# A change to a kernel

A Trainium2 kernel in raw Bass for eight cores. Each change is traced through the code before it is run; then its result is given, and at the end why.

## The inputs

From the reference program:

~~~python
D_MODEL = 1024
BATCH = 1
SEQ = 1024
DEPTH = 1
HG_HEADS = 4
HG_DK = 128
HG_DV = 128
HG_W = HG_HEADS * HG_DK
HG_VW = HG_HEADS * HG_DV
HG_CHUNK = 64
SB_HEADS = 8
SB_DH = 64
SB_W = SB_HEADS * SB_DH
DA_HEADS = 4
DA_DH = 64
DA_DV = 2 * DA_DH
DA_QK = DA_HEADS * 2 * DA_DH
DA_W = DA_HEADS * DA_DV
REL_BUCKETS = 32
REL_MAX_DIST = 128
D_FF = 2816
CONV_W = 3
Q_BLOCK = 128
N_BRANCH = 3
RMS_EPS = 1e-6
IN_SPLITS = (HG_W, HG_W, HG_VW, HG_VW,
             SB_W, SB_W, SB_W,
             DA_QK, DA_QK, DA_W,
             N_BRANCH * D_MODEL)
IN_WIDTH = sum(IN_SPLITS)
kernel_name = 'hybrid_hgrn2_stickbreak_diffattn_block'
_drawn_inputs = setup_inputs
def setup_inputs(seed: int = 0) -> dict:
    key = jax.random.key(seed)
    ks = jax.random.split(key, 18)
    def nrm(k, shape, scale):
        return jax.random.normal(k, shape, jnp.float32) * scale
    ff2 = 2 * D_FF
    return {
        'x': nrm(ks[0], (BATCH, SEQ, D_MODEL), 1.0),
        'attn_norm_w': 1.0 + nrm(ks[1], (DEPTH, D_MODEL), 0.05),
        'w_in': nrm(ks[2], (DEPTH, D_MODEL, IN_WIDTH), D_MODEL ** -0.5),
        'hgrn_lower_bounds': nrm(ks[3], (DEPTH, HG_W), 0.5),
        'hgrn_onorm_w': 1.0 + nrm(ks[4], (DEPTH, HG_DV), 0.05),
        'w_hgrn_out': nrm(ks[5], (DEPTH, HG_VW, D_MODEL), HG_VW ** -0.5),
        'w_sb_out': nrm(ks[6], (DEPTH, SB_W, D_MODEL), SB_W ** -0.5),
        'diff_lambda': nrm(ks[7], (DEPTH, 4, DA_DH), 0.1),
        'diff_onorm_w': 1.0 + nrm(ks[8], (DEPTH, DA_DV), 0.05),
        'w_diff_out': nrm(ks[9], (DEPTH, DA_W, D_MODEL), DA_W ** -0.5),
        'rel_bias': nrm(ks[10], (REL_BUCKETS, DA_HEADS), 0.5),
        'w_out': nrm(ks[11], (DEPTH, D_MODEL, D_MODEL), D_MODEL ** -0.5),
        'ffn_norm_w': 1.0 + nrm(ks[12], (DEPTH, D_MODEL), 0.05),
        'w_up': nrm(ks[13], (DEPTH, D_MODEL, ff2), D_MODEL ** -0.5),
        'conv_w': nrm(ks[14], (DEPTH, CONV_W, ff2), CONV_W ** -0.5),
        'conv_b': nrm(ks[15], (DEPTH, ff2), 0.01),
        'w_down': nrm(ks[16], (DEPTH, D_FF, D_MODEL), D_FF ** -0.5),
        'final_norm_w': 1.0 + nrm(ks[17], (D_MODEL,), 0.05),
    }
def setup_inputs(seed=0):
    import zlib
    import numpy as np
    out = dict(_drawn_inputs(seed))
    spreads = {}
    factors = {'hgrn_onorm_w': 3.697, 'conv_b': 8.0, 'diff_onorm_w': 3.813, 'ffn_norm_w': 3.15}
    for name, (base, spread) in spreads.items():
        noise = np.random.default_rng([zlib.crc32(name.encode()), seed]).standard_normal(out[name].shape)
        drawn = base * np.exp(spread * noise) if base else spread * noise
        out[name] = __import__('jax').numpy.asarray(drawn.astype(out[name].dtype))
    for name, factor in factors.items():
        out[name] = (out[name] * factor).astype(out[name].dtype)
    return out
~~~

## The kernel

This version passes the check below. Parts that the changes do not touch are left out, as marked.

~~~python
from contextlib import ExitStack
import math
import numpy as np
import concourse.bass as bass
from concourse import mybir
F32 = mybir.dt.float32
F32R = mybir.dt.float32r
I32 = mybir.dt.int32
ALU = mybir.AluOpType
ACT = mybir.ActivationFunctionType
AX = mybir.AxisListType
CORES = 8
P = 128
S = 1024
D = 1024
KT = D // P
HALF = 512
NT = S // P
HALO = 2
NQ = P + HALO
OWN = slice(HALO, NQ)
HEADS = 4
DH = 64
BT = 512 // P
LEVELS = 7
STEPS = LEVELS + 1
FT = 2816 // P
DOWN_LAG = 3
EPS = 1e-6
NEG = -1e30
CAUSAL = 3 * NEG
EXP_CAP = 40.0
QK_SCALE = DH ** -0.5
HG_SCALE = P ** -0.5
LAM_INIT = 0.8 - 0.6 * math.exp(0.0)
BUCKETS, MAX_DIST = 32, 128
EXP_LN = "natural_log_exp_and_others"
CHUNK = P
CHUNKS = S // CHUNK
X_SLOTS = 5
PARTIAL = 2
ROWS_AT = 6
OWN_FIRST, OWN_BETWEEN = 3, 4
X_SLOT = (0, 1, 2, 3, 4, 1, 0, 2)
NORMS = (1, 2, 3, 0, 4, 5, 6, 7)
PAST = S - P
ASC = S + 1
DESC = 2 * P - 1
ROW = ASC + DESC
HG, SB, DA = range(3)
W_IN = {"hq": 0, "hf": 4, "hv": 8, "hg": 12, "sq": 16, "sk": 20, "sv": 24, "dq": 28, "dk": 32, "dv": 36, "gate": 40}
SLOTS, LATE_SLOTS = 4, 3
RAW_SLOTS, W_RAW, K_RAW, V_RAW, A_RAW = 9, 8, 8, 1, 4
BANKS = 4
IN_FLIGHT = 12
DMA_SCRATCH = 1024
def mlp_sequence():
    out = []
    for f in range(FT + DOWN_LAG):
        ups = [("up", (f, 0)), ("up", (f, 1))] if f < FT else []
        downs = [("down", (f - DOWN_LAG,))] if f >= DOWN_LAG else []
        out += downs + ups if f == FT - 1 else ups + downs
    return out
def make_units():
    units = [("in", W_IN["hv"] + i) for i in range(4)]
    units += [("in", W_IN[w] + i) for w in ("hq", "hg", "hf") for i in range(4)]
    units += [("in", W_IN["sv"] + i) for i in range(4)]
    units += [("in", W_IN[w] + i) for i in range(4) for w in ("sq", "sk")]
    units += [("in", W_IN[w] + i) for w in ("dv", "dk", "dq") for i in range(4)]
    units += [("in", W_IN["gate"] + i) for i in range(3 * KT)]
    units += [("branch", b, j) for b in range(3) for j in range(KT // 2)]
    units += [("out", d) for d in range(KT)]
    for kind, args in mlp_sequence():
        units.append(("up", args[0] + FT * args[1]) if kind == "up" else ("down", args[0]))
    return units
UNITS = make_units()
AT = {u: n for n, u in enumerate(UNITS)}
def own_after(q):
    units = [(kind, u) for kind in "QG" for u in range(4)]
    at = q - OWN_FIRST
    return units[at:at + 1] if 0 <= at < OWN_BETWEEN else units[OWN_BETWEEN:] if q == CHUNKS - 1 else []
def rooted(q):
    return (2, 1)[q] if q < 2 else q + 1
def normed(q):
    return NORMS.index(q) + 1
def make_groups():
    groups = []
    add = lambda kind, args, unit, parts=KT: groups.append((kind, args, AT[unit], parts))
    values = lambda b, w: [add("V", (b, g, i), ("in", W_IN[w] + 2 * g)) for g in range(2) for i in range(NT)]
    col = lambda w, u: ("in", W_IN[w] + u)
    for q in range(CHUNKS):
        for half in range(2):
            add("V", (HG, half, q), ("in", W_IN["hv"] + 2 * half), KT if q else 2 * KT)
        for kind, u in own_after(q):
            add(kind, (HG, u), col("hq" if kind == "Q" else "hg", u))
    for u in range(4):
        for h in range(2):
            add("F", (u, h), col("hf", u))
    values(SB, "sv")
    for u in range(4):
        if u == 0:
            add("Q", (SB, u), col("sq", u))
        add("K", (SB, u, 0), col("sk", u))
        if u:
            add("Q", (SB, u), col("sq", u))
        add("K", (SB, u, 1), col("sk", u))
    values(DA, "dv")
    for u in range(4):
        for h in range(2):
            add("K", (DA, u, h), col("dk", u))
    for u in range(4):
        add("Q", (DA, u), col("dq", u))
    for n in range(3 * KT):
        add("gate", (n,), col("gate", n))
    for b in range(3):
        for d in range(KT):
            add("y", (b, d), ("branch", b, d // 2), BT)
    for d in range(KT):
        add("out", (d,), ("out", d))
    for f in range(FT):
        for i in range(2):
            add("up", (f, i), ("up", f + FT * i))
    return groups
GROUPS = make_groups()
GROUP_AT = {(kind, args): g for g, (kind, args, _, _) in enumerate(GROUPS)}
def last_unit(g, part):
    kind, args, unit, parts = GROUPS[g]
    if kind == "V":
        return 2 if args[2] == NT - 1 and part == parts - 1 else 0
    if kind in ("F", "K"):
        return 1 if args[-1] == 1 and part == parts - 1 else 0
    if kind == "y":
        return 1 if args[1] % 2 == 1 and part == parts - 1 else 0
    return 1 if part == parts - 1 else 0
def used_events():
    at = {AT["down", f]: ("down_ps", f + 1) for f in range(FT)}
    for g, (_, _, unit, parts) in enumerate(GROUPS):
        for i in range(last_unit(g, parts - 1)):
            at[unit + i] = ("done", g + 1)
    return at
USED = used_events()
assert len(USED) == len(UNITS)
def is_split(n):
    kind, *args = UNITS[n]
    parts = ("hv", "hf", "sv", "sk", "dv", "dk")
    return kind == "down" or (kind == "in" and any(W_IN[w] <= args[0] < W_IN[w] + 4 for w in parts))
SPLITS = [n for n in range(len(UNITS)) if is_split(n)]
SPLIT_OF = {n: i for i, n in enumerate(SPLITS)}
LATE = SPLIT_OF[AT["down", 0]]
def before(i):
    size, first = (SLOTS, 0) if i < LATE else (LATE_SLOTS, LATE)
    return SPLITS[i - size] if i - size >= first else None
def hi_by(i):
    return "act" if i >= LATE or i < SLOTS else "pool"
def lo_by(i):
    return "dve" if i < SLOTS else "pool"
def count_to(by, engine, i):
    return sum(by(m) == engine for m in range(i + 1))
def is_plain(g):
    return GROUPS[g][0] == "V" and GROUPS[g][1][0] != SB
HI_GROUPS = [g for g, group in enumerate(GROUPS) if group[0] in "VK" and not is_plain(g)]
def make_order():
    order = []
    state = {"split": 0, "used": 0, "part": 0, "hi": 0}
    waiting, consumed = [], set()
    def parts_of(*names, together=1):
        out = []
        for first in range(0, len(names), together):
            block = names[first:first + together]
            counts = [1 if name[0] == "down" else GROUPS[GROUP_AT[name]][3] for name in block]
            for part, name in [(part, name) for part in range(counts[0]) for name in block]:
                down, parts = name[0] == "down", counts[0]
                g = None if down else GROUP_AT[name]
                steps = [("down",) + name[1] if down else ("mm", g, part)]
                state["part"] += KT if down else 1
                unit, count = (AT["down", name[1][0]], 1) if down else (GROUPS[g][2], last_unit(g, part))
                consumed.update(range(unit, unit + count))
                while state["used"] in consumed:
                    state["used"] += 1
                at = state["split"]
                if state["part"] - state["hi"] >= HI_GAP and at < len(SPLITS):
                    if state["used"] > (AT["branch", DA, KT // 2 - 1] if before(at) is None else before(at)):
                        steps.append(("hi", at))
                        waiting.append((state["part"] + (LO_LAG if at >= LATE else 0), at))
                        state["split"] += 1
                        state["hi"] = state["part"]
                while waiting and waiting[0][0] <= state["part"]:
                    steps.append(("lo", waiting.pop(0)[1]))
                if part == parts - 1 and not down:
                    steps.insert(1 if name[0] == "out" else len(steps), ("evac", g))
                out.append(steps)
        return out
    def run(parts, between=()):
        between = list(between)
        for n, steps in enumerate(parts):
            while between and between[0][0] <= n:
                order.append(between.pop(0)[1])
            order.extend(steps)
        order.extend(step for _, step in between)
    state["split"] = SLOTS
    order.extend([("sq", 0), ("xw", 0), ("add", 0), ("hi", 0), ("lo", 0), ("sq", 1), ("add", 1), ("xw", 1), ("hi", 1)])
    leaving = []
    for q in range(CHUNKS):
        blocks = [parts_of(("V", (HG, half, q))) for half in range(2)] + [parts_of((kind, (HG, u))) for kind, u in own_after(q)]
        evacs = [step for parts in blocks for steps in parts for step in steps if step[0] == "evac"]
        blocks = [[[step for step in steps if step[0] != "evac"] for steps in parts] for parts in blocks]
        if q == 0:
            run(blocks[0], [(8, ("column",)), (8, ("sum", 0))] + [(13, step) for step in (
                ("sum", 1), ("root", 1), ("column_root",), ("root", 0), ("y", 1), ("lo", 1), ("norm", 1), ("own", 1), ("hi", 2), ("sq", 2),
                ("lo", 2), ("hi", 3), ("add", 2), ("xw", 2), ("lo", 3), ("sq", 3))])
            run(blocks[1])
        elif q == 1:
            run(blocks[0], [(4, ("sum", 2)), (4, ("root", 2)), (4, ("y", 2)), (4, ("norm", 2))])
            order.extend([("add", 3), ("xw", 3)] + leaving + [("sq", 4)])
            run(blocks[1], [(5, ("sum", 3)), (5, ("root", 3)), (5, ("y", 3)), (5, ("norm", 3)), (5, ("add", 4))])
        else:
            if q + 2 < CHUNKS:
                order.append(("xw", q + 2))
# ... lines 219 to 222 left out
            order.extend(leaving)
            if q + 3 < CHUNKS:
                order.extend([("sq", q + 3), ("add", q + 3)])
            run(blocks[0], [(4, ("rows",))] * (q == ROWS_AT))
            run(blocks[1], [(6, ("sum", q + 2))] * (q + 2 < CHUNKS))
            if q == CHUNKS - 1:
                order.extend(evacs[:2])
                for parts, step in zip(blocks[2:], evacs[2:]):
                    run(parts)
                    order.append(step)
                break
            for parts in blocks[2:]:
                run(parts)
        leaving = evacs
    order.append(("wait_start",))
    order.append(("hg_gate",))
    run(parts_of(("F", (0, 0)), ("F", (0, 1))))
# ... lines 240 to 242 left out
    levels = [(24, ("hg_diag",)), (30, ("hg_prep", 0)), (34, ("hg_diag_mm",)), (38, ("hg_prep", 1))]
# ... lines 244 to 246 left out
            levels.append((46 + 7 * l, ("hg_prep", l + 2)))
    levels += [(92, ("hg_inter",)), (99, ("hg_inter_mm",)), (102, ("hg_intra_mm",)),
               (102, ("fin", HG, 0)), (110, ("fin_mm", HG)), (110, ("fin", HG, 1))]
    run(parts_of(*[("V", (SB, g, i)) for g in range(2) for i in range(NT)]),
        [(3, ("hg_state", 2)), (17, ("hg_halo", 2)), (17, ("hg_turn", 3))] + levels[:1]
        + [(27, ("hg_state", 3))] + levels[1:3] + [(37, ("hg_halo", 3))] + levels[3:])
    order.append(("sb_setup",))
    run(parts_of(("Q", (SB, 0)), ("K", (SB, 0, 0)), ("K", (SB, 0, 1))))
    for u in range(1, 4):
        run(parts_of(("K", (SB, u, 0)), ("Q", (SB, u)), ("K", (SB, u, 1))),
            [(at, ("sb", NT * (u - 1) + j)) for j, at in enumerate((2, 5, 8, 10, 16, 18, 20, 22) if u == 1 else (2, 4, 6, 9, 15, 18, 20, 22))])
    run(parts_of(*[("V", (DA, 0, i)) for i in range(NT)]),
        [(7 + 4 * j, ("sb", NT * 3 + j)) for j in range(NT + SB_TAIL)])
    run(parts_of(*[("V", (DA, 1, i)) for i in range(NT)]))
    run(parts_of(*[("K", (DA, u, h)) for u in range(4) for h in range(2)]))
    order.append(("da_load",))
    run(parts_of(*[("Q", (DA, u)) for u in range(4)]))
# ... lines 264 to 290 left out
HI_GAP = 3
DA_FIRST, DA_REST = 24, 24
LO_LAG = 8
TRI, REST, W_EXP, W_LO, PV = 2, 3, 3, 4, 5
SB_TAIL = PV
SIG_TILES = ((0, 2 * KT), (2 * KT, 3 * KT))
NZ, NE, NS, NW = 5, 2, 3, 3
C_SLOTS = 4
SILU_LAG, A_LAG, A_HI_LAG, A_LO_LAG = 1, 1, 2, 2
MASK_COLS = 5 * P + 4 * NQ
ORDER = make_order()
def make_places():
    step_at = {}
    for at, step in enumerate(ORDER):
        step_at[step] = at
    group_end = {}
    for g, (_, _, unit, parts) in enumerate(GROUPS):
        for i in range(last_unit(g, parts - 1)):
            group_end[unit + i] = step_at["mm", g, parts - 1]
    def released(n):
        if n < SLOTS:
            return max(step_at["lo", n], step_at["mm", GROUP_AT["V", (HG, n // 2, 0)], 2 * KT - 1])
        return step_at["lo", SPLIT_OF[n]] if is_split(n) else group_end[n]
    slot = 0
    free = []
    for count, at in ((RAW_SLOTS, lambda i: 0),
                      (W_RAW, lambda i: group_end[SPLITS[LATE - SLOTS + i // 2]]),
                      (K_RAW, lambda i: step_at["da_logits", HEADS - 1, 1]),
                      (V_RAW, lambda i: step_at["da_pv", HEADS - 1]),
                      (A_RAW, lambda i: step_at["evac", GROUP_AT["y", (DA, KT - 1)]])):
# ... lines 321 to 323 left out
    places, issue, last = [], [], 0
    for n in range(len(UNITS)):
        at, slot = min(free)
        free.remove((at, slot))
        last = max(last, at, step_at["norm", 1] if n == SLOTS else 0)
# ... lines 329 to 332 left out
PLACES, ISSUED_AT = make_places()
def product(eng, out, a_hi, a_lo, b_hi, b_lo, start, stop):
    eng.matmul(out, a_hi, b_hi, start=start, stop=False, skip_group_check=True)
    eng.matmul(out, a_hi, b_lo, start=False, stop=False, skip_group_check=True)
    return eng.matmul(out, a_lo, b_hi, start=False, stop=stop, skip_group_check=True)
def f32(ap):
    return ap.bitcast(F32)
def at_least(eng, sem, value):
    if value > 0:
        eng.wait_ge(sem, value)
class Sems(dict):
    def __init__(self, nc, names):
        super().__init__((name, nc.alloc_semaphore(name)) for name in names.split())
SIGNALS = """
# ... lines 347 to 359 left out
def program(nc, dram, out):
    with ExitStack() as outer:
        sem = Sems(nc, SIGNALS)
        raw_in = [nc.alloc_semaphore(f"raw_in{i}") for i in range(IN_FLIGHT)]
        x_in = [nc.alloc_semaphore(f"x_in{i}") for i in range(X_SLOTS)]
        bias_rows = nc.dram_tensor("bias_rows", [HEADS, ROW], F32).ap()
        def sb(ctx, name, shape, dt=F32):
            return ctx.enter_context(nc.sbuf_tensor(name, shape, dt))
        stay = outer
        with ExitStack() as early:
            W = sb(early, "W", [P, SLOTS, 2, KT, P], F32R)
# ... lines 371 to 384 left out
        column = small[:, 56:57]
# ... lines 386 to 389 left out
        def filler(ctx, name, columns):
            sb(ctx, name, [P, columns])
        region_a, region_b = ExitStack(), ExitStack()
        hT = sb(region_a, "hT", [P, KT, 2, S], F32R)
        with ExitStack() as plain:
            v_plain = sb(plain, "v_plain", [P, NT, 2, 4 * P])
# ... lines 396 to 398 left out
            sq = sb(start, "sq", [P, 2, KT, CHUNK])
# ... lines 400 to 475 left out
        ps = [outer.enter_context(nc.psum_tensor(f"ps{i}", [P, 2 * HALF], F32)) for i in range(4)]
        bank = lambda b: ps[b // 2][:, (b % 2) * HALF:(b % 2 + 1) * HALF]
# ... lines 478 to 481 left out
        g_of = lambda kind, *args: GROUP_AT[kind, args]
# ... lines 483 to 489 left out
        def ring(i, part):
            return W[:, i % SLOTS, part] if i < LATE else W_late[:, (i - LATE) % LATE_SLOTS, part]
        def raw_of(n):
            slot = PLACES[n]
            for tiles, count in ((raw, RAW_SLOTS), (raw_w, W_RAW), (raw_k, K_RAW), (raw_v, V_RAW), (raw_a, A_RAW)):
                if slot < count:
                    return tiles[:, slot]
                slot -= count
        def x_of(q):
            return xr[X_SLOT[q]][:]
        def x_loaded(eng, q):
            eng.wait_ge(x_in[X_SLOT[q]], 16 if q < X_SLOTS else 32)
        def raw_loaded(eng, n):
            eng.wait_ge(raw_in[n % IN_FLIGHT], 16 * (n // IN_FLIGHT + 1))
        def split_wait(eng, i):
            engine = lo_by(i)
            eng.wait_ge(s[f"lo_{engine}"], count_to(lo_by, engine, i))
        def out_wait(eng, g):
            count = sum(is_plain(n) == is_plain(g) for n in range(g + 1))
            eng.wait_ge(s["values_out" if is_plain(g) else "evacuated"], count)
        def used_wait(eng, n):
            signal, count = USED[n]
            eng.wait_ge(s[signal], count)
        def make_hi(eng, i):
            raw_loaded(eng, SPLITS[i])
            if i >= LATE and before(i) is None:
                eng.wait_ge(s["m_sum"], 2 * KT)
            if before(i) is not None:
                used_wait(eng, before(i))
        def hi_wait(eng, i):
            engine = hi_by(i)
            eng.wait_ge(s[f"hi_{engine}"], count_to(hi_by, engine, i))
        def fin_tiles(b):
            if b == HG:
                return hg_o, tmp[:, 0:HEADS], by_head(logf[:, 0:HEADS * NQ])
            return da_o[:], by_head(lg[:, 0, 0:HEADS * NQ]), by_head(lg[:, 1, 0:HEADS * NQ])
        @block.sync
        def _(sp):
            def load_x(q):
                if q >= X_SLOTS:
                    sp.wait_ge(s["hT_lo"], normed(X_SLOT[q]))
                    if X_SLOT[q] < 2:
                        sp.wait_ge(s["own_ok"], 2 if X_SLOT[q] == 1 else 3)
                sp.dma_start(x_of(q), dram["x"][q]).then_inc(x_in[X_SLOT[q]], 16)
# ... lines 534 to 554 left out
            def load_bias(u):
                if u >= 2:
                    sp.wait_ge(s["lg_ok"], 1 + 4 * (u - 1))
                src = bias_rows[u, 2:2 + PAST]
                src = bass.AP(src.tensor, src.offset, [[1, P], [1, PAST]])
                sp.dma_start(bias[:, u % 2, P:S], src).then_inc(s[f"head_in{u % 2}"], 16)
# ... lines 561 to 616 left out
        def _(pool):
            pool.memset(ones[:], 1.0).then_inc(s["ones_ok"], 1)
            def copy(out_ap, in_ap):
                return pool.tensor_scalar(out_ap, in_ap, 1.0, 0.0, ALU.mult, ALU.add)
            def split_hi(n):
                if hi_by(n) == "pool":
                    make_hi(pool, n)
                    copy(ring(n, 0), raw_of(SPLITS[n])).then_inc(s["hi_pool"], 1)
            def split_lo(n):
                if lo_by(n) == "pool":
                    hi_wait(pool, n)
                    pool.tensor_tensor(ring(n, 1), raw_of(SPLITS[n]), f32(ring(n, 0)),
                                       ALU.subtract).then_inc(s["lo_pool"], 1)
            def head_bias(u):
                pool.wait_ge(s["head_in%d" % (u % 2)], 16 * (u // 2 + 1))
                pool.tensor_tensor(bias[:, u % 2, P:S], bias[:, u % 2, P:S], pad[:, P:S], ALU.add)
                copy(bias[:, u % 2, 0:P], own_bias[:, u]).then_inc(s["pad_ok"], 1)
            for step in ORDER:
# ... lines 635 to 639 left out
                elif kind == "hg_gate":
                    pool.wait_ge(s["rows_out"], 16)
                    pool.wait_ge(s["hT_lo"], CHUNKS)
                    pool.memset(suffix[:, 0:P], 0.0)
                    pool.memset(suffix[:, P:P + 1], NEG)
                    pool.memset(suffix[:, P + 1:P + 2], 0.0).then_inc(s["zeroed"], 1)
                    out_wait(pool, g_of("V", HG, 1, 0))
                    copy(v_own[:], v_plain[:, 0, 0]).then_inc(s["zeroed"], 1)
                elif kind == "hg_diag":
                    pool.wait_ge(s["arg_ok"], HEADS)
# ... lines 650 to 656 left out
                elif kind == "sb":
                    k = args[0]
                    i = k - W_EXP
                    if 0 <= i < HEADS * NT:
                        pool.wait_ge(s["w_ok"], i + 1)
                        at_least(pool, s["pv_ok"], i - NW + 1)
                        copy(w_hl[:, i % NW, 0], zc[:, i % NZ]).then_inc(s["w_hi"], 1)
                    if k < HEADS * NT:
                        pool.wait_ge(s["sp_ok"], k + 1)
# ... lines 666 to 689 left out
        def _(act):
            act.preload_act_table_set(EXP_LN)
            def split_hi(n):
                if hi_by(n) == "act":
                    make_hi(act, n)
                    act.activation(ring(n, 0), raw_of(SPLITS[n]), ACT.Copy).then_inc(s["hi_act"], 1)
            def evacuate(g):
                kind, args = GROUPS[g][:2]
                ps_g = bank(g % BANKS)
                if kind == "V":
                    b, half, i = args
                    act.wait_ge(s["done"], g + 1)
                    if b == SB and i == 0:
                        act.wait_ge(s["state_ps"], 2 * half + 2)
                    if b == DA and i == 0:
                        act.wait_ge(s["pv_ok"], 2 * NT * (half + 1))
                    cols = slice(2 * P * half, 2 * P * (half + 1))
                    if b == SB and i == 0 and half == 0:
                        act.wait_ge(s["zeroed"], 2)
                    if b == HG and i == 0:
                        act.wait_ge(s["col_step"], 3)
                        act.activation(v_plain[:, 0, 0, cols], ps_g[:, 0:2 * P], ACT.Identity, scale=column).then_inc(s["values_out"], 1)
                    elif b != SB:
                        act.activation(v_plain[:, i, 0, cols], ps_g[:, 0:2 * P], ACT.Copy).then_inc(s["values_out"], 1)
                    else:
                        act.activation(v[:, i, 0, cols], ps_g[:, 0:2 * P], ACT.Copy).then_inc(s["v_hi"], 1)
                elif kind == "K":
                    b, u, h = args
                    act.wait_ge(s["done"], g + 1)
# ... lines 719 to 721 left out
                    else:
                        act.wait_ge(s["pv_ok"], HEADS * NT)
                    cols = slice(HALF * h, HALF * (h + 1))
                    slot = k01[:, u % 2] if b == SB else keys(u)
                    act.activation(slot[:, 0, cols], ps_g, ACT.Copy).then_inc(s["v_hi"], 1)
                elif kind == "F":
                    u, h = args
# ... lines 729 to 731 left out
                    at_least(act, s["turned"], u)
                    act.activation(hge[:, cols], ps_g, ACT.Abs).then_inc(s["abs_ok"], 1)
                    act.wait_ge(s["abs_ok"], n + 1)
                    act.activation(hge[:, cols], hge[:, cols], ACT.Exp, scale=-1.0).then_inc(s["exp_ok"], 1)
                    act.wait_ge(s["exp_ok"], n + 1)
                    act.activation(hge[:, cols], hge[:, cols], ACT.Ln, bias=1.0).then_inc(s["lnf_ok"], 1)
                    if h == 1:
                        out_wait(act, g)
                        act.activation(f128[:, u:u + 1], logf[:, P:P + 1], ACT.Exp).then_inc(s["tiny_ok"], 1)
                        act.activation(k128[:, u:u + 1], hge[:, P:P + 1], ACT.Exp, scale=-1.0).then_inc(s["tiny_ok"], 1)
                        act.wait_ge(s["arg_ok"], u + 1)
                        act.activation(key4[:, u], hge[:, 0:P], ACT.Exp)
# ... lines 744 to 809 left out
            def stick(k):
                K = HEADS * NT
# ... lines 812 to 831 left out
            for step in ORDER:
# ... lines 833 to 939 left out
                elif kind == "norm3":
                    act.preload_act_table_set(EXP_LN)
                    for half in range(2):
                        cols = slice(HALF * half, HALF * (half + 1))
                        act.wait_ge(s["down_ps"], FT + half)
                        act.activation(flat(h2[:])[:, cols], T1[:, cols], ACT.Square,
                                       accum_out=ss3[:, half:half + 1]).then_inc(s["sq3_ok"], 1)
                        if half == 0:
                            act.wait_ge(s["sq3_ok"], 1)
                            act.activation(ss3[:, 0:1], ss3[:, 0:1], ACT.Identity, bias=eps, scale=1.0 / D).then_inc(s["mean3_ok"], 1)
                    act.wait_ge(s["sq3_ok"], 2)
                    act.wait_ge(s["mean3_ok"], 1)
                    act.activation(r3, ss3[:, 1:2], ACT.Ln, bias=ss3[:, 0:1], scale=1.0 / D).then_inc(s["ln3_ok"], 1)
                    act.wait_ge(s["ln3_ok"], 1)
                    act.activation(r3, r3, ACT.Exp, scale=-0.5).then_inc(s["r3_ok"], 1)
                    act.wait_ge(s["r3_ok"], 1)
                    act.wait_ge(s["yw3_ok"], 2)
                    act.activation(y3[:, HALF:D], y3[:, HALF:D], ACT.Identity, scale=r3).then_inc(s["y3_act"], 1)
        @block.vector
        def _(dve):
            def split_lo(n):
                if lo_by(n) == "dve":
                    hi_wait(dve, n)
                    dve.tensor_tensor(ring(n, 1), raw_of(SPLITS[n]), f32(ring(n, 0)),
                                      ALU.subtract).then_inc(s["lo_dve"], 1)
            def evacuate(g):
# ... lines 966 to 969 left out
                if kind == "V" or kind == "K":
                    dve.wait_ge(s["v_hi"], HI_GROUPS.index(g) + 1)
                    if kind == "V":
                        b, half, i = args
                        cols = slice(2 * P * half, 2 * P * (half + 1))
                        dst, src, ps_g = v[:, i, 1, cols], v[:, i, 0, cols], ps_g[:, 0:2 * P]
                    else:
                        b, u, h = args
                        cols = slice(HALF * h, HALF * (h + 1))
                        slot = k01[:, u % 2] if b == SB else keys(u)
                        dst, src = slot[:, 1, cols], slot[:, 0, cols]
                    dve.tensor_tensor(dst, ps_g, f32(src), ALU.subtract).then_inc(s["evacuated"], 1)
                elif kind == "F":
                    log_gates(g, *args)
                elif kind == "up":
                    up(2 * args[0] + args[1])
                else:
# ... lines 987 to 989 left out
                    elif kind == "G":
                        dve.tensor_copy(sg[:, args[1]], ps_g[:, 0:NQ]).then_inc(s["evacuated"], 1)
                    elif kind == "gate":
                        dve.tensor_copy(sig[:, args[0]], ps_g[:, 0:NQ]).then_inc(s["evacuated"], 1)
                    elif kind == "y":
                        merge(g, *args)
                    else:
                        d = args[0]
                        if d == 0:
                            dve.wait_ge(s["x_own_in"], 32)
                            dve.wait_ge(s["m_sum"], 2 * KT)
                        dve.tensor_tensor(x2[:, d], ps_g[:, 0:NQ], x_own[:, d], ALU.add).then_inc(s["evacuated"], 1)
            def queries(g, b, u):
                ps_g = bank(g % BANKS)
                if b == HG:
                    dve.tensor_scalar(q4[:, u], ps_g[:, OWN], HG_SCALE, None, ALU.mult)
                    dve.tensor_scalar(q_halo[:, u], ps_g[:, 0:HALO], HG_SCALE, None, ALU.mult).then_inc(s["evacuated"], 1)
                elif b == SB:
                    dve.wait_ge(s["q_hi"], 2 * u + 2)
# ... lines 1009 to 1053 left out
                dve.tensor_tensor(target, banks, sig[:, 2 * p:2 * p + 2], ALU.mult).then_inc(s["evacuated"], 2)
# ... lines 1055 to 1057 left out
            def tile_pair(p):
                return (tmp[:, 0:2], tmp[:, 2:4], y_pair[:])[p % 3]
            def add_pair(p):
                b, d = divmod(2 * p, KT)
                if p >= KT // 2:
                    out_wait(dve, g_of("y", b, d) + 1)
                    at_least(dve, s["m_sum"], 2 * p - 2 * KT + 2)
                    dve.tensor_tensor(m[:, d:d + 2], m[:, d:d + 2], tile_pair(p), ALU.add).then_inc(s["m_sum"], 2)
# ... lines 1066 to 1086 left out
            def keep(n):
                dve.wait_ge(s["step_ps"], n + 1)
                if n == 0:
                    dve.wait_ge(s["zeroed"], 3)
                    dve.wait_ge(s["levels_in"], 16)
                at_least(dve, s["keep_ok"], n)
                mask = LEVELS if n == 0 else n - 1
                dve.copy_predicated(score, levels[:, mask:mask + 1].to_broadcast([P, HEADS, P]),
                                    by_head(bank(4 + n % 2))).then_inc(s["keep_ok"], 1)
# ... lines 1096 to 1126 left out
            def stick(k):
                K = HEADS * NT
# ... lines 1129 to 1145 left out
            def negate_max(u):
                dve.wait_ge(s["lg_ok"], 1 + 4 * u + 4)
                dve.tensor_tensor(mx, half_mx[:, 0], half_mx[:, 1], ALU.max).then_inc(s["mx_ok"], 1)
                dve.wait_ge(s["mx_ok"], u + 1)
                dve.tensor_scalar(nm, mx, -1.0, None, ALU.mult).then_inc(s["nm_ok"], 1)
            def difference(u):
                n = 5 + 3 * u
                dve.wait_ge(s["p_ok"], 1 + 2 * u + 2)
                dve.reciprocal(rs, sm).then_inc(s["comb_ok"], 1)
                dve.wait_ge(s["comb_ok"], n)
                dve.tensor_tensor(rl, rs[:, 1:2], neg_lam, ALU.mult).then_inc(s["comb_ok"], 1)
                dve.tensor_scalar(lg[:, 0], lg[:, 0], rs[:, 0:1], None, ALU.mult).then_inc(s["comb_ok"], 1)
                dve.wait_ge(s["comb_ok"], n + 2)
                dve.scalar_tensor_tensor(out=lg[:, 0], in0=lg[:, 1], scalar=rl, in1=lg[:, 0], op0=ALU.mult,
                                         op1=ALU.add).then_inc(s["w_ready"], 1)
            for step in ORDER:
# ... lines 1162 to 1283 left out
                elif kind == "norm3":
                    dve.wait_ge(s["final_in"], 16)
                    for half in range(2):
                        cols = slice(HALF * half, HALF * (half + 1))
                        dve.wait_ge(s["sq3_ok"], half + 1)
                        dve.tensor_tensor(y3[:, cols], T1[:, cols], final_w[:, cols], ALU.mult).then_inc(s["yw3_ok"], 1)
                    dve.wait_ge(s["r3_ok"], 1)
# ... lines 1291 to 1293 left out
        def _(pe):
            def own_product(g, n, kt, moving, first, last):
                return pe.matmul(bank(g % BANKS)[:, 0:NQ], raw_of(n)[:, kt], moving, start=first, stop=last, skip_group_check=True)
            def raw_values(g, part):
                unit, k = GROUPS[g][2] + part // KT, part % KT
                if k == 0:
                    raw_loaded(pe, unit)
                    pe.wait_ge(s["xw_ok"], 1)
                cols = slice(P * (part // KT), P * (part // KT + 1))
                return pe.matmul(bank(g % BANKS)[:, cols], x_of(0)[:, k], raw_of(unit)[:, k], start=k == 0, stop=k == KT - 1,
                                 skip_group_check=True)
            def part_of(g, part):
# ... lines 1306 to 1308 left out
                if first:
                    if g >= BANKS:
                        out_wait(pe, g - BANKS)
                if kind == "V" and args[0] == HG and args[2] == 0:
                    mm = raw_values(g, part)
                elif first:
                    if is_split(n):
                        split_wait_all(SPLIT_OF[n] + (kind == "V"))
                    else:
                        raw_loaded(pe, n)
                if kind == "V" and args[0] == HG and args[2] == 0:
                    pass
                elif kind == "V":
                    b, half, i = args
                    if b == HG and half == 0 and first:
                        pe.wait_ge(s["hT_lo"], normed(i))
                    rows = slice(P * i, P * (i + 1))
                    slot = SPLIT_OF[n] % SLOTS
                    w_hi, w_lo = (W[:, slot:slot + 2, w, part] for w in range(2))
                    mm = product(pe, ps_g[:, 0:2 * P], hT[:, part, 0, rows], hT[:, part, 1, rows], w_hi, w_lo, first, last)
                elif kind in "FK":
                    cols = slice(HALF * args[-1], HALF * (args[-1] + 1))
                    mm = product(pe, ps_g, ring(SPLIT_OF[n], 0)[:, part], ring(SPLIT_OF[n], 1)[:, part], hT[:, part, 0, cols],
# ... lines 1332 to 1336 left out
                elif kind == "y":
                    b, d = args
                    if first and d == 0:
                        if b == SB:
                            pe.wait_ge(s["so_hi"], 2 * HEADS)
                        else:
                            pe.wait_ge(s["fin_o"], 1 if b == HG else 2)
                    kt = BT * (d % 2) + part
                    mm = own_product(g, n, kt, oT[b][:, part], first, last)
# ... lines 1346 to 1355 left out
            def down(f):
                n, last = AT["down", f], f == FT - 1
                n = SPLIT_OF[n]
                split_wait_all(n)
                pe.wait_ge(s["a_lo"], f + 1)
                for half in range(2):
                    cols = slice(HALF * half, HALF * (half + 1))
                    w_hi, w_lo = (flat(ring(n, part))[:, cols] for part in range(2))
                    mm = product(pe, T1[:, cols], a_hl[:, f, 0], a_hl[:, f, 1], w_hi, w_lo, False, last)
                    if half == 1 or last:
                        mm.then_inc(s["down_ps"], 1)
            def split_wait_all(n):
                for k in ({n, n - 1} if n else {n}):
                    split_wait(pe, k)
            def stick(k):
                K = HEADS * NT
# ... lines 1372 to 1405 left out
                if i >= 0:
                    u, j = divmod(i, NT)
                    pe.wait_ge(s["w_lo"], i + 1)
                    if j == 0:
                        at_least(pe, s["so_hi"], 2 * u)
                        out_wait(pe, g_of("V", SB, u // 2, NT - 1))
                    cols = slice(P * u, P * (u + 1))
                    mm = product(pe, bank(7)[:, 0:2 * NQ], v[:, j, 0, cols], v[:, j, 1, cols], w_hl[:, i % NW, 0],
                                 w_hl[:, i % NW, 1], j == 0, j == NT - 1)
                    mm.then_inc(s["pv_ok"], 1)
            for step in ORDER:
                kind, args = step[0], step[1:]
# ... lines 1418 to 1436 left out
                elif kind == "rows":
                    pe.wait_ge(s["rows_in"], 64)
                    pe.wait_ge(s["ln_ok"], CHUNKS)
                    for i in range(3):
                        cols = slice(HALF * i, min(ROW, HALF * (i + 1)))
                        pe.matmul(bank(5 + i)[0:HEADS, 0:cols.stop - cols.start], hot[:, ROW:ROW + HEADS], hot[:, cols],
                                  start=True, stop=True).then_inc(s["row_ps"], 1)
                elif kind == "hg_turn":
                    u = args[0]
                    if u == 0:
                        pe.wait_ge(s["row_ok"], 3)
                        pe.wait_ge(s["ln_ok"], CHUNKS)
                    pe.wait_ge(s["tiny_ok"], 2 * u + 2)
                    at_least(pe, s["krow_ok"], u)
# ... lines 1451 to 1457 left out
                elif kind == "hg_state":
                    u = args[0]
                    cols = slice(P * u, P * (u + 1))
                    if u == 0:
                        out_wait(pe, g_of("V", HG, 1, NT - 1))
                    pe.wait_ge(s["xT_ok"], u + 1)
                    at_least(pe, s["s128_ok"], u)
                    for i in range(1, NT):
# ... lines 1466 to 1468 left out
                    pe.matmul(bank(6)[:, P:2 * P], krow[:], v_plain[0:1, 1, 0, cols], start=True, stop=True,
                              skip_group_check=True).then_inc(s["state_ps"], 1)
                elif kind == "hg_halo":
                    u = args[0]
                    pe.wait_ge(s["s128_ok"], u + 1)
                    if u == 0:
                        out_wait(pe, g_of("Q", HG, HEADS - 1))
                    at = 2 * P + 2 * u
                    pe.matmul(bank(7)[:, at:at + 1], S129[:], q_halo[:, u, 0:1], start=True, stop=True, skip_group_check=True)
# ... lines 1478 to 1556 left out
                elif kind == "da_pv":
# ... lines 1558 to 1560 left out
                    pe.wait_ge(s["wT_dve"], u + 1)
                    pe.wait_ge(s["halo_put"], u + 1)
                    if u == 0:
                        out_wait(pe, g_of("V", DA, 1, NT - 1))
                    for j in range(NT):
                        mm = pe.matmul(bank(6)[:, 0:NQ], v_plain[:, j, 0, cols], wT[:, j], start=j == 0, stop=j == NT - 1,
                                       skip_group_check=True)
# ... lines 1568 to 1588 left out
    sb = np.concatenate([eye, own, 1 - own, past, 1 - past, neg.reshape(P, -1)], axis=1).astype(np.float32)
# ... lines 1590 to 1607 left out
def col_tiles(w):
    r, c = w.shape
    return w.reshape(r // P, P, c // P, P).transpose(2, 1, 0, 3)
def kernel(**inputs):
# ... lines 1612 to 1614 left out
    tiles = {"in": col_tiles(a["w_in"][0]), "out": col_tiles(a["w_out"][0]), "up": col_tiles(a["w_up"][0])}
# ... lines 1616 to 1633 left out
    for core in range(CORES):
        first = P * core
        earlier = x[:first][::-1]
        rows = np.concatenate([x[first:first + P], earlier, np.zeros((PAST - first, D), x.dtype)])
# ... lines 1638 to 1644 left out
    dram = {n: nc.dram_tensor("in_" + n, v.shape, mybir.dt.from_np(v.dtype), kind="ExternalInput").ap()
            for n, v in maps[0].items()}
    out = nc.dram_tensor("out0", (P, D), F32, kind="ExternalOutput").ap()
# ... lines 1648 to 1652 left out
~~~

## The check

Each version is built for the chip and then run in the instruction-level simulator with its race detector on. The run must end, and the outputs must be finite and agree with the reference within bounds. A version can fail by a data race, a semaphore race, a deadlock, NaN or inf, wrong values, a read of memory that it has not written, or a refusal by the build. The simulator fills memory that was never written with NaN and refuses most reads of bytes that still belong to an earlier tile.

## Change 1, to the kernel above

~~~diff
--- before.py
+++ after.py
@@ -48,6 +48,7 @@
 DESC = 2 * P - 1
 ROW = ASC + DESC
 HG, SB, DA = range(3)
+LEFT, RIGHT, BOTH = range(3)
 W_IN = {"hq": 0, "hf": 4, "hv": 8, "hg": 12, "sq": 16, "sk": 20, "sv": 24, "dq": 28, "dk": 32, "dv": 36, "gate": 40}
 SLOTS, LATE_SLOTS = 4, 3
 RAW_SLOTS, W_RAW, K_RAW, V_RAW, A_RAW = 9, 8, 8, 1, 4
@@ -83,14 +84,22 @@
     return (2, 1)[q] if q < 2 else q + 1
 def normed(q):
     return NORMS.index(q) + 1
+def value_order(b):
+    if b == HG:
+        return [(half, i) for i in range(NT) for half in ((BOTH,) if 0 < i < NT - 1 else (LEFT, RIGHT))]
+    if b == DA:
+        return [(half, i) for half in (LEFT, RIGHT) for i in range(NT)]
+    return [(LEFT, i) for i in range(2)] + [(BOTH, i) for i in range(2, NT)] + [(RIGHT, i) for i in range(2)]
+def value_cols(half):
+    return slice(0, 4 * P) if half == BOTH else slice(2 * P * half, 2 * P * (half + 1))
 def make_groups():
     groups = []
     add = lambda kind, args, unit, parts=KT: groups.append((kind, args, AT[unit], parts))
-    values = lambda b, w: [add("V", (b, g, i), ("in", W_IN[w] + 2 * g)) for g in range(2) for i in range(NT)]
+    values = lambda b, w: [add("V", (b, half, i), ("in", W_IN[w] + 2 * (half == RIGHT))) for half, i in value_order(b)]
     col = lambda w, u: ("in", W_IN[w] + u)
     for q in range(CHUNKS):
-        for half in range(2):
-            add("V", (HG, half, q), ("in", W_IN["hv"] + 2 * half), KT if q else 2 * KT)
+        for half in [half for half, i in value_order(HG) if i == q]:
+            add("V", (HG, half, q), ("in", W_IN["hv"] + 2 * (half == RIGHT)), KT if q else 2 * KT)
         for kind, u in own_after(q):
             add(kind, (HG, u), col("hq" if kind == "Q" else "hg", u))
     for u in range(4):
@@ -126,7 +135,10 @@
 def last_unit(g, part):
     kind, args, unit, parts = GROUPS[g]
     if kind == "V":
-        return 2 if args[2] == NT - 1 and part == parts - 1 else 0
+        b, half, i = args
+        ends = {(HG, LEFT, NT - 1): 2, (HG, RIGHT, NT - 1): 2, (SB, BOTH, NT - 1): 2, (SB, RIGHT, 1): 2, (DA, LEFT, NT - 1): 2,
+                (DA, RIGHT, NT - 1): 2}
+        return ends.get(args, 0) if part == parts - 1 else 0
     if kind in ("F", "K"):
         return 1 if args[-1] == 1 and part == parts - 1 else 0
     if kind == "y":
@@ -197,11 +209,23 @@
                 order.append(between.pop(0)[1])
             order.extend(steps)
         order.extend(step for _, step in between)
+    def run_chunk(blocks, first=(), middle=(), second=()):
+        if len(blocks) == 2:
+            run(blocks[0], first)
+            order.extend(middle)
+            run(blocks[1], second)
+        else:
+            run(blocks[0], [(at // 2, step) for at, step in first] + [(KT // 2, step) for step in middle]
+                + [(KT // 2 + at // 2, step) for at, step in second])
+    def wide(steps):
+        return [(at if at <= 16 else 16 + (at - 16) // 2 if at <= 112 else at - 48, step) for at, step in steps]
+    values = lambda b: parts_of(*[("V", (b, half, i)) for half, i in value_order(b)])
     state["split"] = SLOTS
     order.extend([("sq", 0), ("xw", 0), ("add", 0), ("hi", 0), ("lo", 0), ("sq", 1), ("add", 1), ("xw", 1), ("hi", 1)])
     leaving = []
     for q in range(CHUNKS):
-        blocks = [parts_of(("V", (HG, half, q))) for half in range(2)] + [parts_of((kind, (HG, u))) for kind, u in own_after(q)]
+        chunk = [half for half, i in value_order(HG) if i == q]
+        blocks = [parts_of(("V", (HG, half, q))) for half in chunk] + [parts_of((kind, (HG, u))) for kind, u in own_after(q)]
         evacs = [step for parts in blocks for steps in parts for step in steps if step[0] == "evac"]
         blocks = [[[step for step in steps if step[0] != "evac"] for steps in parts] for parts in blocks]
         if q == 0:
@@ -210,9 +234,9 @@
                 ("lo", 2), ("hi", 3), ("add", 2), ("xw", 2), ("lo", 3), ("sq", 3))])
             run(blocks[1])
         elif q == 1:
-            run(blocks[0], [(4, ("sum", 2)), (4, ("root", 2)), (4, ("y", 2)), (4, ("norm", 2))])
-            order.extend([("add", 3), ("xw", 3)] + leaving + [("sq", 4)])
-            run(blocks[1], [(5, ("sum", 3)), (5, ("root", 3)), (5, ("y", 3)), (5, ("norm", 3)), (5, ("add", 4))])
+            run_chunk(blocks[:len(chunk)], [(4, ("sum", 2)), (4, ("root", 2)), (4, ("y", 2)), (4, ("norm", 2))],
+                      [("add", 3), ("xw", 3)] + leaving + [("sq", 4)],
+                      [(5, ("sum", 3)), (5, ("root", 3)), (5, ("y", 3)), (5, ("norm", 3)), (5, ("add", 4))])
         else:
             if q + 2 < CHUNKS:
                 order.append(("xw", q + 2))
@@ -223,15 +247,14 @@
             order.extend(leaving)
             if q + 3 < CHUNKS:
                 order.extend([("sq", q + 3), ("add", q + 3)])
-            run(blocks[0], [(4, ("rows",))] * (q == ROWS_AT))
-            run(blocks[1], [(6, ("sum", q + 2))] * (q + 2 < CHUNKS))
+            run_chunk(blocks[:len(chunk)], [(4, ("rows",))] * (q == ROWS_AT), (), [(6, ("sum", q + 2))] * (q + 2 < CHUNKS))
             if q == CHUNKS - 1:
                 order.extend(evacs[:2])
                 for parts, step in zip(blocks[2:], evacs[2:]):
                     run(parts)
                     order.append(step)
                 break
-            for parts in blocks[2:]:
+            for parts in blocks[len(chunk):]:
                 run(parts)
         leaving = evacs
     order.append(("wait_start",))
@@ -247,17 +270,15 @@
             levels.append((46 + 7 * l, ("hg_prep", l + 2)))
     levels += [(92, ("hg_inter",)), (99, ("hg_inter_mm",)), (102, ("hg_intra_mm",)),
                (102, ("fin", HG, 0)), (110, ("fin_mm", HG)), (110, ("fin", HG, 1))]
-    run(parts_of(*[("V", (SB, g, i)) for g in range(2) for i in range(NT)]),
+    run(values(SB), wide(
         [(3, ("hg_state", 2)), (17, ("hg_halo", 2)), (17, ("hg_turn", 3))] + levels[:1]
-        + [(27, ("hg_state", 3))] + levels[1:3] + [(37, ("hg_halo", 3))] + levels[3:])
+        + [(27, ("hg_state", 3))] + levels[1:3] + [(37, ("hg_halo", 3))] + levels[3:]))
     order.append(("sb_setup",))
     run(parts_of(("Q", (SB, 0)), ("K", (SB, 0, 0)), ("K", (SB, 0, 1))))
     for u in range(1, 4):
         run(parts_of(("K", (SB, u, 0)), ("Q", (SB, u)), ("K", (SB, u, 1))),
             [(at, ("sb", NT * (u - 1) + j)) for j, at in enumerate((2, 5, 8, 10, 16, 18, 20, 22) if u == 1 else (2, 4, 6, 9, 15, 18, 20, 22))])
-    run(parts_of(*[("V", (DA, 0, i)) for i in range(NT)]),
-        [(7 + 4 * j, ("sb", NT * 3 + j)) for j in range(NT + SB_TAIL)])
-    run(parts_of(*[("V", (DA, 1, i)) for i in range(NT)]))
+    run(values(DA), [(7 + 4 * j, ("sb", NT * 3 + j)) for j in range(NT + SB_TAIL)])
     run(parts_of(*[("K", (DA, u, h)) for u in range(4) for h in range(2)]))
     order.append(("da_load",))
     run(parts_of(*[("Q", (DA, u)) for u in range(4)]))
@@ -643,7 +664,7 @@
                     pool.memset(suffix[:, 0:P], 0.0)
                     pool.memset(suffix[:, P:P + 1], NEG)
                     pool.memset(suffix[:, P + 1:P + 2], 0.0).then_inc(s["zeroed"], 1)
-                    out_wait(pool, g_of("V", HG, 1, 0))
+                    out_wait(pool, g_of("V", HG, RIGHT, 0))
                     copy(v_own[:], v_plain[:, 0, 0]).then_inc(s["zeroed"], 1)
                 elif kind == "hg_diag":
                     pool.wait_ge(s["arg_ok"], HEADS)
@@ -699,20 +720,21 @@
                 if kind == "V":
                     b, half, i = args
                     act.wait_ge(s["done"], g + 1)
-                    if b == SB and i == 0:
-                        act.wait_ge(s["state_ps"], 2 * half + 2)
+                    if b == SB and (half, i) in ((LEFT, 0), (BOTH, 2)):
+                        act.wait_ge(s["state_ps"], 2 if half == LEFT else HEADS)
                     if b == DA and i == 0:
-                        act.wait_ge(s["pv_ok"], 2 * NT * (half + 1))
-                    cols = slice(2 * P * half, 2 * P * (half + 1))
-                    if b == SB and i == 0 and half == 0:
+                        act.wait_ge(s["pv_ok"], 2 * NT if half == LEFT else HEADS * NT)
+                    cols = value_cols(half)
+                    ps_g = ps_g[:, 0:cols.stop - cols.start]
+                    if b == SB and i == 0 and half == LEFT:
                         act.wait_ge(s["zeroed"], 2)
                     if b == HG and i == 0:
                         act.wait_ge(s["col_step"], 3)
-                        act.activation(v_plain[:, 0, 0, cols], ps_g[:, 0:2 * P], ACT.Identity, scale=column).then_inc(s["values_out"], 1)
+                        act.activation(v_plain[:, 0, 0, cols], ps_g, ACT.Identity, scale=column).then_inc(s["values_out"], 1)
                     elif b != SB:
-                        act.activation(v_plain[:, i, 0, cols], ps_g[:, 0:2 * P], ACT.Copy).then_inc(s["values_out"], 1)
+                        act.activation(v_plain[:, i, 0, cols], ps_g, ACT.Copy).then_inc(s["values_out"], 1)
                     else:
-                        act.activation(v[:, i, 0, cols], ps_g[:, 0:2 * P], ACT.Copy).then_inc(s["v_hi"], 1)
+                        act.activation(v[:, i, 0, cols], ps_g, ACT.Copy).then_inc(s["v_hi"], 1)
                 elif kind == "K":
                     b, u, h = args
                     act.wait_ge(s["done"], g + 1)
@@ -971,8 +993,8 @@
                     dve.wait_ge(s["v_hi"], HI_GROUPS.index(g) + 1)
                     if kind == "V":
                         b, half, i = args
-                        cols = slice(2 * P * half, 2 * P * (half + 1))
-                        dst, src, ps_g = v[:, i, 1, cols], v[:, i, 0, cols], ps_g[:, 0:2 * P]
+                        cols = value_cols(half)
+                        dst, src, ps_g = v[:, i, 1, cols], v[:, i, 0, cols], ps_g[:, 0:cols.stop - cols.start]
                     else:
                         b, u, h = args
                         cols = slice(HALF * h, HALF * (h + 1))
@@ -1313,19 +1335,20 @@
                     mm = raw_values(g, part)
                 elif first:
                     if is_split(n):
-                        split_wait_all(SPLIT_OF[n] + (kind == "V"))
+                        split_wait_all(SPLIT_OF[n] + (0 if kind != "V" else 3 if args[1] == BOTH else 1))
                     else:
                         raw_loaded(pe, n)
                 if kind == "V" and args[0] == HG and args[2] == 0:
                     pass
                 elif kind == "V":
                     b, half, i = args
-                    if b == HG and half == 0 and first:
+                    if b == HG and first:
                         pe.wait_ge(s["hT_lo"], normed(i))
                     rows = slice(P * i, P * (i + 1))
                     slot = SPLIT_OF[n] % SLOTS
-                    w_hi, w_lo = (W[:, slot:slot + 2, w, part] for w in range(2))
-                    mm = product(pe, ps_g[:, 0:2 * P], hT[:, part, 0, rows], hT[:, part, 1, rows], w_hi, w_lo, first, last)
+                    tiles = 4 if half == BOTH else 2
+                    w_hi, w_lo = (W[:, slot:slot + tiles, w, part] for w in range(2))
+                    mm = product(pe, ps_g[:, 0:tiles * P], hT[:, part, 0, rows], hT[:, part, 1, rows], w_hi, w_lo, first, last)
                 elif kind in "FK":
                     cols = slice(HALF * args[-1], HALF * (args[-1] + 1))
                     mm = product(pe, ps_g, ring(SPLIT_OF[n], 0)[:, part], ring(SPLIT_OF[n], 1)[:, part], hT[:, part, 0, cols],
@@ -1408,7 +1431,7 @@
                     pe.wait_ge(s["w_lo"], i + 1)
                     if j == 0:
                         at_least(pe, s["so_hi"], 2 * u)
-                        out_wait(pe, g_of("V", SB, u // 2, NT - 1))
+                        out_wait(pe, g_of("V", SB, *((BOTH, NT - 1) if u < 2 else (RIGHT, 1))))
                     cols = slice(P * u, P * (u + 1))
                     mm = product(pe, bank(7)[:, 0:2 * NQ], v[:, j, 0, cols], v[:, j, 1, cols], w_hl[:, i % NW, 0],
                                  w_hl[:, i % NW, 1], j == 0, j == NT - 1)
@@ -1459,7 +1482,7 @@
                     u = args[0]
                     cols = slice(P * u, P * (u + 1))
                     if u == 0:
-                        out_wait(pe, g_of("V", HG, 1, NT - 1))
+                        out_wait(pe, g_of("V", HG, RIGHT, NT - 1))
                     pe.wait_ge(s["xT_ok"], u + 1)
                     at_least(pe, s["s128_ok"], u)
                     for i in range(1, NT):
@@ -1561,7 +1584,7 @@
                     pe.wait_ge(s["wT_dve"], u + 1)
                     pe.wait_ge(s["halo_put"], u + 1)
                     if u == 0:
-                        out_wait(pe, g_of("V", DA, 1, NT - 1))
+                        out_wait(pe, g_of("V", DA, RIGHT, NT - 1))
                     for j in range(NT):
                         mm = pe.matmul(bank(6)[:, 0:NQ], v_plain[:, j, 0, cols], wT[:, j], start=j == 0, stop=j == NT - 1,
                                        skip_group_check=True)
~~~

### Trace

1. The diff, hunk by hunk.
 - `LEFT, RIGHT, BOTH` constants.
 - `value_order`, `value_cols`, `make_groups`: value groups become 512 columns wide for HG tiles 1..6 and SB tiles 2..7; DA stays in halves. Group numbers and banks `g % BANKS` shift.
 - `last_unit`: new table for weight consumption.
 - `run_chunk`, `wide`, `values`, and their uses in `make_order`: step positions compressed.
 - Pool `hg_gate`: key renamed.
 - ACT evacuate: waits on `state_ps`, `pv_ok`, `zeroed`, and widths.
 - DVE evacuate: widths.
 - PE `part_of`: split waits, `hT_lo` wait, W slots, PSUM width.
 - PE `stick`: keys changed; `hg_state`, `da_pv`: keys renamed.

2. Group order. HG gives (LEFT,0),(RIGHT,0),(BOTH,1)..(BOTH,6),(LEFT,7),(RIGHT,7). With `own_after`, q0 is g0,g1; q1 g2; q2 g3; q3 g4 plus Q g5; q4 g6,g7; q5 g8,g9; q6 g10,g11; q7 g12,g13 and G g14..g17. SB has 2+6+2 = 10 groups, DA 16. All printed lookups exist: `("V",(HG,n//2,0))` for n<4 is LEFT or RIGHT, and the renamed keys match. Unseen lookups in omitted lines are not judged.

3. Do the `USED` entries still cover every unit? HG: (LEFT,7) frees hv0,1 and (RIGHT,7) hv2,3. SB: (BOTH,7) starts at unit sv0 and frees sv0,1; (RIGHT,1) starts at sv2 and frees sv2,3. DA: both halves at i=7. Every unit is covered, so the assert holds. The last reader of sv0 is (BOTH,7), since no LEFT group follows; sv2's last reader is (RIGHT,1). Overwriting slots early is excluded: `used_wait` waits for exactly those `done` counts.

4. Are the W slots in bounds? `W[:, slot:slot + tiles, w, part]` with four tiles needs slot 0. hv are splits 0..3, hf 4..7, sv 8..11. BOTH starts at split 0 or 8, and 0 % 4 = 8 % 4 = 0. RIGHT starts at split 2, 10 or, for DA, 18, slot 2, two tiles. The slice has 4 × 128 = 512 moving columns, writing 512 fp32 = 2 KiB, one bank exactly. The Trainium skill's PSUM page allows one bank and 512 columns per matmul. Legal.

5. Are all four tiles ready? BOTH calls `split_wait_all(SPLIT_OF[n] + 3)`, waiting for splits 3 and 2, or 11 and 10. For hv `lo_by` is dve and count 4 includes splits 0 and 1. For sv the pool count at split 11 includes 8 and 9. Each lo waits on its hi. In `ORDER`, lo 3 comes inside q0's first block, before chunk 1. Split 11 needs hf3 used: at the last part of F(3,1), used reaches 16 > 15, so hi 11 and, with zero lag, lo 11 are emitted there, before SB begins. No backward wait.

6. Banks and evacuation for HG. Evacuations of chunk q come in chunk q+1 before its values, except q0's, which come in the middle of g2. g4 needs g0, evacuated in q1; g6 needs g2, evacuated in q2; g12 needs g8, evacuated in q6; g14 needs g10, evacuated at q7's start; g16 and g17 need g12 and g13, whose evacuations are `evacs[:2]` before the G blocks. All are earlier in `ORDER`. Plain groups leave in g order, so `values_out` counts identify them; Q groups use `evacuated`.

7. `run_chunk` at q=1, one block of 8: sum/root/y/norm 2 at 2, middle (add 3, xw 3, evacuations 0 and 1, sq 4) at 4, sum 3 onward at 4+2=6. Relative order is the former one. Middle chunk q=4: sum 6 at 4+3=7, inside eight parts. q=6: rows at 2, after the chunk's opening steps. Some of those lie in omitted lines, but their order is not altered. At q=7 two V blocks remain, so `evacs[:2]` are both V.

 Does each chunk have its `hT`? The `hT_lo` wait now applies to every HG group with i>0, including BOTH; chunk 1 waits 1, chunk 3 waits 3. Without that condition change half 2 would have skipped the wait; it is present.

8. SB positions. `wide` is monotone: 3→3, 17→16, 24→20, 27→21, 30→23, 34→25, 37→26, 102→59, 110→63. Ties keep list order. The total is 80 parts.

9. Suspicion: does a wide SB evacuation overwrite columns the HG state still reads? `hg_state` u reads `v_plain[..., cols]` of head u; the old waits imply that `v` shares these bytes. (LEFT,0) waits `state_ps` 2 and writes columns 0..255, read by heads 0 and 1 only. (LEFT,1) follows on ACT. (BOTH,2) writes all 512 columns and waits `HEADS` = 4. (RIGHT,0) writes columns 256..511 later. Each increment sits on the last matmul of its state, and the skill's TensorE page gives matmuls program-order completion. `zeroed` 2, for the `v_own` copy, is held by the first group (LEFT,0). No race.

10. Does that stronger wait deadlock? (BOTH,2) occupies parts 16..23 and its evacuation follows part 23. `hg_state` 3 sits at 21, after `hg_turn` 3 at 16. Its printed waits, `xT_ok` 4 and `s128_ok` 3, concern turn 3 and state 2, both earlier; the lines raising them are omitted. The PE reuses the (BOTH,2) group's bank four groups later, at part 48. ACT therefore waits on PE work already ahead of it. Had position 27 stayed uncompressed, the evacuation at 23 would have preceded state 3 on ACT, though the PE could still have reached it.

11. Are the next splits released in time? sk splits 12,13 need sv0,1 used, true at part 64; 14,15 need sv2,3, true at part 80. `parts_of` emits their hi steps only after those uses, and `K (SB,0,*)` needs splits 12 and 11. The remaining steps are emitted in the following runs. Raw places are computed from the same `ORDER`.

12. DVE and PV. DVE subtracts `v[:, i, 0, cols]` from `ps_g[:, 0:512]` after the matching `v_hi`, one PSUM input, equal shapes. ACT and DVE reads of the bank are ordered by `v_hi`; the PE's rewrite by `evacuated`. `HI_GROUPS` order equals execution order. PV heads 0,1 wait (BOTH,7), after (LEFT,0..1) and (BOTH,2..7): all eight tiles. Heads 2,3 wait (RIGHT,1), which adds tiles 0 and 1 on the right.

13. DA. Order LEFT 0..7 then RIGHT 0..7 is the old one; joining the two runs leaves the last `sb` step at 7+48=55, within the first 64 parts. `pv_ok` waits are 16 and 32, matching the former values. `da_pv` waits (RIGHT,7), the last.

14. Forecast weighing. Nothing printed fails. The riskiest new access is the 512-column write of (BOTH,2) over `v_plain` columns of heads 2 and 3; `act.wait_ge(s["state_ps"], 2 if half == LEFT else HEADS)` closes it, with state 3 at part 21 preventing a cycle. Residual risk lies in omitted lines with fixed group keys or counts, and in memory sharing not shown. A pass is the likely result.

Verdict before the run: it passes the check (chance of passing: 86 in 100).

### Result

The version passed the check.

## Why change 1 passed

A near version failed with a data race:

~~~text
PsumBankConflict: PSUM bank conflict (core 0): DVE READ(ps0) and the earlier PE WRITE(ps0) both use PSUM bank 1, partitions 0-31, and nothing orders them: the earlier instruction is PE instruction #2329 and engine DVE is only synchronized with PE instructions through #2325.
Prior Instruction I-6146 :  PE Matmult out=[dt.float32@ps0_set+512:[[1024, 128], [1, 130]]] in=[dt.float32@oT0_set+390:[[520, 128], [1, 130]], dt.float32@raw_w_set+3456:[[8192, 128], [1, 128]]] start_tensor_calc=False stop_tensor_calc=True tile_size=(128, 128) tile_position=(0, 0)  update:S[done]++1
[cut]
~~~

From that version to this one (the hunks that bear on the fault; 4 others are left out):

~~~diff
--- before.py
+++ after.py
@@ -87,5 +87,5 @@
 def value_order(b):
     if b == HG:
-        return [(half, i) for i in range(NT) for half in ((LEFT, RIGHT) if i == 0 else (BOTH,))]
+        return [(half, i) for i in range(NT) for half in ((BOTH,) if 0 < i < NT - 1 else (LEFT, RIGHT))]
     if b == DA:
         return [(half, i) for half in (LEFT, RIGHT) for i in range(NT)]
~~~

The easiest place to break was group parity, far from the edited value tiles. `bank(g % BANKS)` gives each group its bank, and each `ps` tensor holds two banks. The merge is one DVE instruction on two groups: `dve.tensor_tensor(target, banks, sig[:, 2 * p:2 * p + 2], ALU.mult).then_inc(s["evacuated"], 2)`. How `banks` is formed is left out, but the message has a DVE read of ps0 that takes in bank 1 while PE still writes an even `d` there. So an even `d` must start on an even bank.

Here the value groups number 10 + 10 + 16 = 36, and 64 other groups precede the first `y`, which is g100, bank 0. The kernel before had 48 + 64 = 112, also bank 0. The near version had one BOTH group at the last HG tile: 9 + 10 + 16 = 35, so `y` began at g99, bank 3. Its pairs straddled the tensors, and d = 2 (or 6) fell on bank 1.

The PE instruction named reads `oT0` at 390 = 3 × 130 and weight tile 3 of its slot, the last part of an even `d`. DVE is synchronized through #2325, four instructions earlier, likely the previous group's end (`BT` is 4). Splitting the last tile with `((BOTH,) if 0 < i < NT - 1 else (LEFT, RIGHT))` restores the parity. The rule on conflicts is the message's; the Trainium skill's PSUM page agrees.

The trace in hindsight. The forecast was right. But the decisive risk was not tested: step 1 noted that banks `g % BANKS` shift, step 6 followed this only through the HG chunks, and no step counted groups up to `y`, where one DVE read takes two banks. Step 14 ranked the (BOTH,2) write as riskiest; its wait on `state_ps` does close that write, yet the near version failed elsewhere. The recounted numbers of steps 2 to 13 hold, among them 80 SB parts, state 3 at part 21, and the last stick step at 55. Steps 2, 7, 9 and 10 left unseen lookups, chunk steps, shared bytes or increments open; the pass settles these for the simulator only. The chip: not run.

To carry over. When a change alters how many groups rotate through PSUM banks, recount the group index modulo the bank count at every later consumer that reads several banks in one instruction.
